# A change to a kernel

A Trainium2 kernel in raw Bass. Each change is traced through the code before it is run; then its result is given, and at the end why.

## The inputs

From the reference program:

~~~python
D_MODEL = 1024
BATCH = 1
SEQ = 256
DEPTH = 2
N_EVEN = (DEPTH + 1) // 2
N_ODD = DEPTH // 2
NORM_EPS = 1e-6
D_FF = 2816
CONV_WIDTH = D_MODEL // 2
CONV_GROUPS = 8
CONV_TAPS = 3
RWKV_WIDTH = D_MODEL - CONV_WIDTH
RWKV_HEAD = 64
RWKV_HEADS = RWKV_WIDTH // RWKV_HEAD
DECAY_RANK = 32
ICLR_RANK = 32
GATE_RANK = 96
RWKV_GN_EPS = 64e-5
RWKV_SHIFT_COLS = 3 * RWKV_WIDTH + DECAY_RANK + ICLR_RANK + GATE_RANK
EVEN_IN = 3 * CONV_WIDTH + RWKV_SHIFT_COLS
_RWKV_SPLITS = (RWKV_WIDTH, 2 * RWKV_WIDTH, 3 * RWKV_WIDTH,
                3 * RWKV_WIDTH + DECAY_RANK, 3 * RWKV_WIDTH + DECAY_RANK + ICLR_RANK)
MLA_HEADS = 8
Q_RANK = 384
KV_RANK = 256
NOPE_DIM = 128
ROPE_DIM = 64
V_DIM = 128
QK_DIM = NOPE_DIM + ROPE_DIM
ODD_IN = Q_RANK + KV_RANK + ROPE_DIM
ROPE_THETA = 10000.0
Q_BLOCK = 128
ATTN_SCALE = QK_DIM ** -0.5
DEPTH_2 = 1
CHUNK = 64
D_CONV = 512
CONV_WIDTH_2 = 31
N_HEADS = 8
HEAD_DIM = 64
D_ATTN = N_HEADS * HEAD_DIM
D_MIX = D_CONV + D_ATTN
EPS = 1e-6
def setup_inputs(seed=0):
    out = dict(first_inputs(seed))
    for name, value in second_inputs(seed + 1).items():
        if name != "x":
            out[name + "_2"] = value
    return out
def setup_inputs(seed=0):
    import zlib
    import numpy as np
    out = dict(_drawn_inputs(seed))
    spreads = {}
    factors = {'rwkv_w_up': 3.009,
     'rwkv_k_k': 4.663,
     'rwkv_k_a': 7.826,
     'rwkv_ln_w': 8.0,
     'rwkv_ln_b': 5.745,
     'mla_q_a_norm': 8.0,
     'mla_kv_a_norm': 8.0,
     'mla_q_norm': 8.0,
     'mla_k_norm': 8.0,
     'ffn1_norm_2': 3.399,
     'conv_b_2': 3.432,
     'conv_ln_b_2': 7.648,
     'out_norm_conv_2': 12.328,
     'ffn2_norm_2': 4.72,
     'mix_norm_2': 3.93,
     'conv_ln_g_2': 4.027,
     'out_norm_attn_2': 8.0}
    for name, (base, spread) in spreads.items():
        noise = np.random.default_rng([zlib.crc32(name.encode()), seed]).standard_normal(out[name].shape)
        drawn = base * np.exp(spread * noise) if base else spread * noise
        out[name] = __import__('jax').numpy.asarray(drawn.astype(out[name].dtype))
    for name, factor in factors.items():
        out[name] = (out[name] * factor).astype(out[name].dtype)
    return out
~~~

## The kernel

This version passes the check below. Parts that the changes do not touch are left out, as marked.

~~~python
from contextlib import ExitStack
import numpy as np
import concourse.bass as bass
from concourse import mybir
F32 = mybir.dt.float32
F32R = mybir.dt.float32r
I32 = mybir.dt.int32
ALU = mybir.AluOpType
ACT = mybir.ActivationFunctionType
X = mybir.AxisListType.X
P = 128
T = 256
D = 1024
KD = D // P
F_FF = 2816
NORM_EPS = 1e-6
GU, DN = 2048, 1024
# ... lines 18 to 38 left out
class Steps:
    def __init__(self, sem, names):
        self.sem, self.value, self.finished = sem, {n: i + 1 for i, n in enumerate(names)}, 0
        assert len(self.value) == len(names)
    def done(self, instruction, name):
        self.finished += 1
        assert self.value[name] == self.finished, (name, self.value[name], self.finished)
        instruction.then_inc(self.sem, 1)
# ... lines 47 to 49 left out
for _name, _n in (("ident", P), ("ones", P), ("head_ones", P), ("inv_freq", ROPE // 2),
# ... lines 51 to 53 left out
    CONST_COLS[_name] = slice(_at, _at + _n)
# ... lines 55 to 86 left out
for _name, _n in (("norms", NORMS * KD), ("conv_w", CONV_TAPS * 4), ("mu", 14), ("a0", 4),
# ... lines 88 to 90 left out
    PARAM_COLS[_name] = slice(_at, _at + _n)
# ... lines 92 to 184 left out
    f = list(rows(col(5 * RW, HEADS)))
    o = list(rows(a["w_out_2"][0]))
    o = o[4:] + o[:4]
    add(ag[0][0:4], ag[0][4:6])
    add(ag[0][6:8] + k[0:2], k[2:4])
    add(k[4:8], f)
    add(q[0:4], q[4:6])
    add(q[6:8] + ag[1][0:2], ag[1][2:4])
    add(ag[1][4:8], v[0:2])
    add(v[2:6], v[6:8])
    add(o[0:2], o[2:3])
    add(o[3:5], o[5:6])
    add(o[6:7], o[7:8])
    ffn2(a["ffn2_w13_2"], a["ffn2_w2_2"])
    units = np.stack(units)
    return np.ascontiguousarray(units[:, :, :GU]), np.ascontiguousarray(units[:, :, GU:])
def build(nc, units_gu, units_dn, x_in, positions, constants, params, low_rank, final_gain, out, stages=STAGES):
    first_pair, n_units = [], 0
    for kind in stages:
        first_pair.append(n_units // 2)
        n_units += UNITS[kind]
    last_unit = [2 * b + UNITS[k] for b, k in zip(first_pair, stages)]
    with ExitStack() as ctx:
        def sb(name, shape, dt=F32):
            return ctx.enter_context(nc.sbuf_tensor(name, shape, dt))
        def sem(name):
            return ctx.enter_context(nc.semaphore(name))
        raw_gu = sb("raw_gu", [P, 2, GU])
        raw_dn = sb("raw_dn", [P, 2, DN])
        gu_hi, gu_lo = sb("gu_hi", [P, 2, GU], F32R), sb("gu_lo", [P, 2, GU], F32R)
        dn_hi, dn_lo = sb("dn_hi", [P, 2, DN], F32R), sb("dn_lo", [P, 2, DN], F32R)
        x = sb("x", [P, 2, D])
        h_both = sb("h_both", [P, KD, 2, T], F32R)
        h_hi, h_lo = h_both[:, :, 0, :], h_both[:, :, 1, :]
        silu = sb("silu", [P, 2, T])
        act32 = sb("act32", [P, 2, T])
        act_hi, act_lo = sb("act_hi", [P, 2, T], F32R), sb("act_lo", [P, 2, T], F32R)
        sumsq, rstd, rstd_half = sb("sumsq", [P, 2]), sb("rstd", [P, 2]), sb("rstd_half", [P, 2])
        eps_col = sb("eps_col", [P, 3])
        cst = sb("cst", [P, CONSTS])
        par = sb("par", [P, PARAMS])
        lora = sb("lora", [P, 2, RW])
        SLOT = 1032
        arena = sb("arena", [P, 21, SLOT])
        small = sb("small", [P, 64])
        mla_stats = sb("mla_stats", [P, 104])
        xn = arena[:, 19:21, 0:D]
        gain_row = arena[:, 18, 0:D]
        rstd_diag = arena[:, 17, 0:T].rearrange("p (t n) -> p t n", t=2)
        rstd_row = arena[:, 17, T:2 * T]
        banks = ctx.enter_context(nc.psum_tensor("banks", [P, 8, 512], F32))
        def const(name, n=P):
            return cst[0:n, CONST_COLS[name]]
        def pcol(name, i=0, n=P, at=0):
            c = PARAM_COLS[name].start + i
            return par[at:at + n, c:c + 1]
        def c4(s):
            return arena[:, s, 0:4 * T].rearrange("p (j t) -> p j t", j=4)
        def flat(s, n=4 * T, m=P):
            return arena[0:m, s, 0:n]
        ident = const("ident")
        x_loaded = [sem("x_loaded_0"), sem("x_loaded_1")]
        ident_loaded, params_loaded = sem("ident_loaded"), sem("params_loaded")
        consts_loaded, gain_loaded = sem("consts_loaded"), sem("gain_loaded")
        quarters_summed = sem("quarters_summed")
        gu_landed = [sem("gu_landed_0"), sem("gu_landed_1")]
        dn_landed = [sem("dn_landed_0"), sem("dn_landed_1")]
# ... lines 252 to 259 stand in the diff
        xT_ready, h_hi_ready, h_lo_ready = sem("xT_ready"), sem("h_hi_ready"), sem("h_lo_ready")
        diag_ready, half_ready, row_summed, row_ready = (sem(n) for n in ("diag_ready", "half_ready", "row_summed",
                                                                          "row_ready"))
        eps_ready = sem("eps_ready")
        x_ready, stored = sem("x_ready"), sem("stored")
        first_gate_landed, first_gate = [sem("first_gate_landed_0"), sem("first_gate_landed_1")], sem("first_gate")
        ones_loaded, second_gate = sem("ones_loaded"), sem("second_gate")
        final_squares, final_bias, final_root = sem("final_squares"), sem("final_bias"), sem("final_root")
        gained_ready, final_ready = sem("gained_ready"), sem("final_ready")
        last_stored = sem("last_stored")
        GATE_HALF, UP_HALF = slice(0, D), slice(D, 2 * D)
        GATE_PARTS = slice(0, D // 2), slice(D // 2, D)
        def quarter(t, c):
            return x[:, t, c * 512:(c + 1) * 512]
        lo_half = arena[:, 16, 0:4 * T].rearrange("p (u i t) -> p u i t", u=2, i=2)
        def landed(eng, sems, pair, p):
            eng.wait_ge(sems[p], 16 * (pair + 1))
        def count(eng, s, value):
            if not isinstance(value, int) or value > 0:
                eng.wait_ge(s, value)
        def hi_gu(act, pair, p):
            landed(act, gu_landed, pair, p)
            count(act, gu_used, 2 * pair + p - 1)
            nc.scalar.copy(gu_hi[:, p, :], raw_gu[:, p, :]).then_inc(gu_hi_ready, 1)
        def load_dn(eng, pair, p):
            count(eng, dn_lo_ready, 2 * pair + p - 1)
            eng.dma_start(raw_dn[:, p, :], units_dn[bass.ds(2 * pair + p, 1), :, :].rearrange("a p n -> p (a n)")
                          ).then_inc(dn_landed[p], 16)
        def hi_dn(act, pair, p, n=DN):
            landed(act, dn_landed, pair, p)
            count(act, dn_used, 2 * pair + p - 1)
            nc.scalar.copy(dn_hi[:, p, 0:n], raw_dn[:, p, 0:n]).then_inc(dn_hi_ready, 1)
        def lo_gu(dve, pair, p):
            dve.wait_ge(gu_hi_ready, 2 * pair + p + 1)
            nc.vector.tensor_tensor(gu_lo[:, p, :], raw_gu[:, p, :], gu_hi[:, p, :].bitcast(F32),
                                    ALU.subtract).then_inc(gu_lo_ready, 1)
        def lo_dn(dve, pair, p, n=DN):
            dve.wait_ge(dn_hi_ready, 2 * pair + p + 1)
            count(dve, dn_lo_ready, 2 * pair + p)
            nc.vector.tensor_tensor(dn_lo[:, p, 0:n], raw_dn[:, p, 0:n], dn_hi[:, p, 0:n].bitcast(F32),
                                    ALU.subtract).then_inc(dn_lo_ready, 1)
        def lo_dn_pool(pool, pair, p, n=DN):
            pool.wait_ge(dn_hi_ready, 2 * pair + p + 1)
            count(pool, dn_lo_ready, 2 * pair + p)
            nc.gpsimd.tensor_tensor(dn_lo[:, p, 0:n], raw_dn[:, p, 0:n], dn_hi[:, p, 0:n].bitcast(F32),
                                    ALU.subtract).then_inc(dn_lo_ready, 1)
        def three_products(out, left, right, first, last, begun=None):
            pairs = ((left[0], right[0]), (left[0], right[1]), (left[1], right[0]))
            for i, (a, b) in enumerate(pairs):
                ins = nc.tensor.matmul(out, a, b, start=first and i == 0, stop=last and i == 2)
                if begun is not None and i == 0:
                    ins.then_inc(begun, 1)
            return ins
        SEAM = (("hi", 0), ("hi", 1), ("hi", 2), ("lo", 0), ("hi", 3), ("lo", 1), ("lo", 2), ("lo", 3))
        def part_of_h(pe, s, part, b):
            pe.wait_ge(h_hi_ready if part == "hi" else h_lo_ready, 4 * s + b + 1)
            return 2 * b, 2 * b + 1
        def high_products(out, w, h, first):
            nc.tensor.matmul(out, w[0], h, start=first, stop=False)
            return nc.tensor.matmul(out, w[1], h, start=False, stop=False)
        def rstds_before(s):
            return 2 * sum(k != "mla" for k in stages[:s])
        def first_bank(s):
            return 4 if s and stages[s - 1] == "mla" else 0
        def h_hi_act(act, s):
            for b in range(4):
                act.wait_ge(xT_ready, 4 * s + b + 1)
                for i in range(2):
                    k = 2 * b + i
                    ins = nc.scalar.activation(h_hi[:, k, :], banks[:, first_bank(s) + b, i * T:(i + 1) * T], ACT.Copy,
# ... lines 330 to 343 left out
                                 ).then_inc(rstd_ready, 1)
            act.wait_ge(rstd_ready, rstds_before(s) + 1)
            nc.scalar.activation(rstd[:, :], rstd[:, :], ACT.Exp, scale=-0.5).then_inc(rstd_ready, 1)
        def h_lo_dve(dve, s):
            for b in range(4):
                dve.wait_ge(h_hi_ready, 4 * s + b + 1)
                for i in range(2):
                    k = 2 * b + i
                    ins = nc.vector.scalar_tensor_tensor(
                        out=h_lo[:, k, :], in0=banks[:, first_bank(s) + b, i * T:(i + 1) * T],
                        scalar=pcol("norms", s * KD + k),
                        in1=h_hi[:, k, :].bitcast(F32), op0=ALU.mult, op1=ALU.subtract)
                ins.then_inc(h_lo_ready, 1)
        def gained_pe(pe, s):
            order = [(t, b) for t in range(2) for b in range(4)] if s == 0 else [(t, b) for b in range(4) for t in range(2)]
            for t, b in order:
                if s == 0:
                    pe.wait_ge(x_loaded[t], 16)
                elif b % 2 == 0:
                    pe.wait_ge(x_ready, 4 * s - 4 + 2 * t + b // 2 + 1)
                for i in range(2):
                    ins = nc.tensor.transpose(banks[:, first_bank(s) + b, i * T + t * P:i * T + (t + 1) * P],
                                              x[:, t, (2 * b + i) * P:(2 * b + i + 1) * P], ident)
                if t == 1:
                    ins.then_inc(xT_ready, 1)
        def rstd_row_dve(dve, s):
            dve.wait_ge(rstd_ready, rstds_before(s) + 2)
            nc.vector.tensor_scalar(rstd_half[:, :], rstd[:, :], 0.5, None, ALU.mult).then_inc(half_ready, 1)
            for t in range(2):
                ins = nc.vector.tensor_scalar(rstd_diag[:, t, :], ident, rstd[:, t:t + 1], None, ALU.mult)
            ins.then_inc(diag_ready, 1)
        def rstd_row_pe(pe, s):
            if s == 0:
                pe.wait_ge(ones_loaded, 16)
            pe.wait_ge(diag_ready, ffn_index(s) + 1)
            for t in range(2):
                ins = nc.tensor.matmul(banks[:, 7, t * P:(t + 1) * P], const("ones"), rstd_diag[:, t, :], start=True, stop=True)
            ins.then_inc(row_summed, 1)
        def rstd_row_act(act, s):
            act.wait_ge(row_summed, ffn_index(s) + 1)
            nc.scalar.copy(rstd_row, banks[:, 7, 0:T]).then_inc(row_ready, 1)
        def ffn_index(s):
            return sum(k == "ffn" for k in stages[:s])
        def add_to_x(dve, s):
            if s + 1 < len(stages) and stages[s] != "ffn":
                lo_gu(dve, first_pair[s + 1], 0)
            if stages[s] == "ffn":
                dve.wait_ge(half_ready, ffn_index(s) + 1)
            elif stages[s] == "fox":
                wait(dve, FX, "act", "rs_conv")
                wait(dve, FX, "dve", ("attn", 3))
            scale = rstd_half if stages[s] == "ffn" else FST["rs_conv"] if stages[s] == "fox" else None
            for t in range(2):
                for c in range(2):
                    if 2 * t + c < 3:
                        dve.wait_ge(quarters_summed, 3 * s + 2 * t + c + 1)
                    else:
                        dve.wait_ge(gu_used if stages[s] == "even" else dn_used, last_unit[s])
                    nc.vector.scalar_tensor_tensor(
                        out=x[:, t, c * 512:(c + 1) * 512], in0=banks[:, (0 if stages[s] == "mla" else 4) + 2 * t + c, :],
                        scalar=1.0 if scale is None else scale[:, t:t + 1],
                        in1=x[:, t, c * 512:(c + 1) * 512], op0=ALU.mult, op1=ALU.add).then_inc(x_ready, 1)
        FIRST_BOTH, LAST_BOTH = 2, FFN_UNITS - 2
        def both_before(f):
            return f // FFN_UNITS * (LAST_BOTH - FIRST_BOTH + 1) - FIRST_BOTH
        def ffn_act(act, pair, p, f, ahead, both=None, load=True):
            if load:
# ... lines 411 to 422 stand in the diff
            nc.scalar.copy(act_hi[:, p, :], act32[:, p, :]).then_inc(act_hi_ready, 1)
            if ahead and both is None:
                hi_gu(act, pair + 1, p)
        FIRST_UP_BANKS = (5, 3)
        SECOND_BANK = 2
        def seam_bank(s):
            return 4 - first_bank(s)
        def ffn_dve(dve, pair, p, f, ahead, both=None, bank=None, up_bank=None):
            if both is None:
                bank = 2 * p if bank is None else bank
                up_bank = bank if up_bank is None else up_bank
                dve.wait_ge(gu_used, 2 * pair + p + 1)
                nc.vector.tensor_tensor(silu[:, p, :], banks[:, bank, 0:T], rstd_row, ALU.mult).then_inc(gate_ready, 1)
                dve.wait_ge(silu_ready, f + 1)
# ... lines 437 to 447 stand in the diff
                dve.wait_ge(silu_ready, f + 1)
                dve.wait_ge(halves_added, 2 * both + 2)
                nc.vector.tensor_tensor(act32[:, p, :], silu[:, p, :], act32[:, p, :], ALU.mult).then_inc(act_ready, 1)
                lo_gu(dve, pair + 1, p)
            dve.wait_ge(act_hi_ready, f + 1)
            nc.vector.tensor_tensor(act_lo[:, p, :], act32[:, p, :], act_hi[:, p, :].bitcast(F32),
                                    ALU.subtract).then_inc(act_lo_ready, 1)
            if ahead and both is None:
                lo_gu(dve, pair + 1, p)
        def ffn_first_up(pe, s):
            pair, bank = first_pair[s], seam_bank(s)
            if s > 0:
                pe.wait_ge(gu_lo_ready, 2 * pair + 1)
            gate, up = banks[:, bank, 0:T], banks[:, FIRST_UP_BANKS[0] if s == 0 else bank, T:2 * T]
            def gate_part(part, b):
                if s == 0 and part == "hi" and b % 2 == 0:
                    pe.wait_ge(first_gate, b + 2)
                for k in part_of_h(pe, s, part, b):
                    w = slice(k * P, (k + 1) * P)
                    if part == "hi":
                        high_products(gate, (gu_hi[:, 0, w], gu_lo[:, 0, w]), h_hi[:, k, :], k == 0)
                    else:
                        nc.tensor.matmul(gate, gu_hi[:, 0, w], h_lo[:, k, :], start=False, stop=k == KD - 1)
            if s == 0:
                for part, b in (("hi", 0), ("hi", 1), ("hi", 2), ("hi", 3), ("lo", 0), ("lo", 1)):
                    gate_part(part, b)
                pe.wait_ge(gu_hi_ready, 1)
                for k in range(KD):
                    w = slice((KD + k) * P, (KD + k + 1) * P)
                    nc.tensor.matmul(up, gu_hi[:, 0, w], h_hi[:, k, :], start=k == 0, stop=False)
                for b in (2, 3):
                    gate_part("lo", b)
                for k in range(KD):
                    w = slice((KD + k) * P, (KD + k + 1) * P)
                    nc.tensor.matmul(up, gu_hi[:, 0, w], h_lo[:, k, :], start=False, stop=False)
                pe.wait_ge(gu_lo_ready, 1)
                for k in range(KD):
                    w = slice((KD + k) * P, (KD + k + 1) * P)
                    ins = nc.tensor.matmul(up, gu_lo[:, 0, w], h_hi[:, k, :], start=False, stop=k == KD - 1)
                ins.then_inc(gu_used, 1)
                return
            for part, b in SEAM:
                gate_part(part, b)
            for k in range(KD):
                w = slice((KD + k) * P, (KD + k + 1) * P)
                ins = three_products(up, (gu_hi[:, 0, w], gu_lo[:, 0, w]), (h_hi[:, k, :], h_lo[:, k, :]),
                                     k == 0, k == KD - 1)
            ins.then_inc(gu_used, 1)
        def high_first(s):
            return s == 0 or stages[s - 1] == "even"
        def second_up_high_first(pe, s):
            pair = first_pair[s]
            for side in range(2):
                if s == 0:
                    pe.wait_ge((second_gate, gu_hi_ready)[side], side + 1)
                else:
                    pe.wait_ge(gu_hi_ready, 2 * pair + 2)
                for k in range(KD):
                    w = slice((side * KD + k) * P, (side * KD + k + 1) * P)
                    sums = banks[:, (SECOND_BANK, FIRST_UP_BANKS[1])[side], side * T:(side + 1) * T]
                    nc.tensor.matmul(sums, gu_hi[:, 1, w], h_hi[:, k, :], start=k == 0, stop=False)
                    nc.tensor.matmul(sums, gu_hi[:, 1, w], h_lo[:, k, :], start=False, stop=False)
            pe.wait_ge(gu_lo_ready, 2 * pair + 2)
            for side in range(2):
                for k in range(KD):
                    w = slice((side * KD + k) * P, (side * KD + k + 1) * P)
                    sums = banks[:, (SECOND_BANK, FIRST_UP_BANKS[1])[side], side * T:(side + 1) * T]
# ... lines 515 to 537 stand in the diff
            for t in range(2):
                tok = slice(t * P, (t + 1) * P)
                for c in range(2):
                    w = slice(c * 512, (c + 1) * 512)
                    ins = three_products(banks[:, 4 + 2 * t + c, :], (act_hi[:, p, tok], act_lo[:, p, tok]),
                                         (dn_hi[:, p, w], dn_lo[:, p, w]), first, last)
                    if last and 2 * t + c < 3:
                        ins.then_inc(quarters_summed, 1)
            ins.then_inc(dn_used, 1)
        def ffn_number(s):
            return FFN_UNITS * sum(k == "ffn" for k in stages[:s])
        HALF = FFN_UNITS // 2
        FINAL_SS, FINAL_BIAS, FINAL_R = small[:, 52:56], small[:, 56:58], small[:, 58:60]
        x_gained = raw_gu[:, 0, 0:512]
        FINAL_X = 4 * len(stages)
        def final_root_act(act, t):
            act.wait_ge(final_bias, t + 1)
            act.wait_ge(final_squares, 2 * t + 2)
            nc.scalar.activation(FINAL_R[:, t:t + 1], FINAL_SS[:, 2 * t + 1:2 * t + 2], ACT.Ln, scale=1.0 / D,
                                 bias=FINAL_BIAS[:, t:t + 1]).then_inc(final_root, 1)
            act.wait_ge(final_root, 2 * t + 1)
            nc.scalar.activation(FINAL_R[:, t:t + 1], FINAL_R[:, t:t + 1], ACT.Exp, scale=-0.5).then_inc(final_root, 1)
        def final_act(act):
            nc.scalar.preload_act_table_set("natural_log_exp_and_others")
            def square(i):
                act.wait_ge(x_ready, FINAL_X - 3 + i)
                nc.scalar.activation(xn[:, i // 2, i % 2 * 512:(i % 2 + 1) * 512], quarter(i // 2, i % 2), ACT.Square,
                                     accum_out=FINAL_SS[:, i:i + 1]).then_inc(final_squares, 1)
            for i in range(3):
                square(i)
            final_root_act(act, 0)
            square(3)
            final_root_act(act, 1)
            act.wait_ge(gained_ready, 1)
            act.wait_ge(final_root, 4)
            nc.scalar.activation(quarter(1, 0), x_gained, ACT.Copy, scale=FINAL_R[:, 1:2]).then_inc(final_ready, 1)
            act.wait_ge(final_ready, 1)
            act.dma_start(out[:, 1, 0:512], quarter(1, 0)).then_inc(last_stored, 16)
            act.wait_ge(last_stored, 16)
        def final_pool(pool):
            for t in range(2):
                pool.wait_ge(final_squares, 2 * t + 1)
                nc.gpsimd.tensor_scalar(FINAL_BIAS[:, t:t + 1], FINAL_SS[:, 2 * t:2 * t + 1], 1.0 / D, NORM_EPS,
                                        ALU.mult, ALU.add).then_inc(final_bias, 1)
        def final_dve(dve):
            dve.wait_ge(gain_loaded, 16)
            dve.wait_ge(x_ready, FINAL_X)
            dve.wait_ge(gu_hi_ready, n_units - 1)
            dve.wait_ge(gu_lo_ready, n_units - 1)
            nc.vector.tensor_tensor(x_gained, quarter(1, 0), gain_row[:, 0:512], ALU.mult).then_inc(gained_ready, 1)
            def scaled(t, c):
                nc.vector.scalar_tensor_tensor(out=quarter(t, c), in0=quarter(t, c), scalar=FINAL_R[:, t:t + 1],
                                               in1=gain_row[:, c * 512:(c + 1) * 512], op0=ALU.mult, op1=ALU.mult
                                               ).then_inc(x_ready, 1)
            dve.wait_ge(final_root, 2)
            scaled(0, 0)
            scaled(0, 1)
            dve.wait_ge(final_root, 4)
            scaled(1, 1)
        def ffn_all_act(act, s):
            b, f = first_pair[s], ffn_number(s)
            if s == 0:
                h_hi_act(act, s)
                landed(act, gu_landed, 0, 0)
                nc.scalar.copy(gu_hi[:, 0, UP_HALF], raw_gu[:, 0, UP_HALF]).then_inc(gu_hi_ready, 1)
                for t in range(2):
                    squares_act(act, s, t, loaded=True)
                inverse_root_act(act, s)
                landed(act, gu_landed, 0, 1)
                nc.scalar.copy(gu_hi[:, 1, GATE_HALF], raw_gu[:, 1, GATE_HALF]).then_inc(second_gate, 1)
                act.wait_ge(second_gate, 1)
                nc.scalar.copy(gu_hi[:, 1, UP_HALF], raw_gu[:, 1, UP_HALF]).then_inc(gu_hi_ready, 1)
# ... lines 610 to 630 left out
        def ffn_all_dve(dve, s):
            b, f = first_pair[s], ffn_number(s)
            if s == 0:
                for i, part in enumerate(GATE_PARTS):
                    dve.wait_ge(first_gate_landed[i], 16)
                    nc.vector.tensor_copy(gu_hi[:, 0, part], raw_gu[:, 0, part]).then_inc(first_gate, 1)
                    dve.wait_ge(first_gate, 2 * i + 1)
                    nc.vector.tensor_tensor(gu_lo[:, 0, part], raw_gu[:, 0, part], gu_hi[:, 0, part].bitcast(F32),
# ... lines 639 to 643 left out
            else:
                if s == 0:
                    dve.wait_ge(gu_hi_ready, 1)
                    nc.vector.tensor_tensor(gu_lo[:, 0, UP_HALF], raw_gu[:, 0, UP_HALF], gu_hi[:, 0, UP_HALF].bitcast(F32),
                                            ALU.subtract).then_inc(gu_lo_ready, 1)
# ... lines 649 to 678 left out
        def ffn_all_pe(pe, s):
# ... lines 680 to 685 left out
            else:
                ffn_up(pe, b, 1, f + 1, both=False)
# ... lines 688 to 694 left out
            ffn_up(pe, b + 1 + i, 0, f + 2 + 2 * i, both=s + 1 < len(stages))
            ffn_down(pe, b + i, 1, f + 1 + 2 * i, False, False)
            ffn_up(pe, b + 1 + i, 1, f + 3 + 2 * i, both=False)
# ... lines 698 to 709 left out
        def gu_weights(pe, s, u):
            pair, p = unit(s, u)
            pe.wait_ge(gu_lo_ready, 2 * pair + p + 1)
            return lambda a, n: (gu_hi[:, p, a:a + n], gu_lo[:, p, a:a + n])
# ... lines 714 to 717 left out
        def channel_tile(out, w, base, m=P):
            for k in range(KD):
                ins = three_products(out, w(base + k * m, m), (h_hi[:, k, :], h_lo[:, k, :]), k == 0, k == KD - 1)
            return ins
        def part_used(eng, s, u, part):
            eng.wait_ge((gu_used, dn_used)[part], 2 * first_pair[s] + u + 1)
# ... lines 724 to 789 left out
        def rows64(g):
            return slice(64 * g, 64 * g + 64)
        def problem(g, j, m):
            return 8 * g + 2 * j + m
        def chunk_of(n):
            return slice(n * CHUNK, (n + 1) * CHUNK)
        QUADS = [(j, m, g, c) for j in range(4) for m in range(2) for g in range(2) for c in range(2)]
        EV = {}
        if "even" in stages:
            for eng, names in zip(("pe", "act", "dve", "pool"), even_names()):
                EV[eng] = Steps(sem(f"rwkv_{eng}_steps"), names)
        def after(eng, who, name):
            if who == "pe" and name[0] == "tile" and name[1] % 3:
                part_used(eng, stages.index("even"), name[1] // 3, name[1] % 3 - 1)
            else:
                eng.wait_ge(EV[who].sem, EV[who].value[name])
# ... lines 806 to 830 left out
        def even_act(act, s):
# ... lines 832 to 847 left out
            def copy_a(g, first):
                return cp(ga.rearrange("p (g b q) c -> p g b q c", g=2, b=2)[:, g, :, :, CHUNK:P],
                          two(first)[:, :, 0:256].rearrange("p b (q c) -> p b q c", c=CHUNK))
# ... lines 851 to 991 left out
            def conv_hi(a, b):
                for j in range(a, b):
                    after(act, "dve", ("y_conv", j))
                    done(cp(h_hi[:, j, :], c4(YC)[:, j, :]), ("conv_hi", j))
# ... lines 996 to 1007 left out
            for j in range(4):
                after(act, "dve", ("gated", j))
                done(cp(h_hi[:, 4 + j, :], c4(YS)[:, j, :]), ("y_hi", j))
# ... lines 1011 to 1015 left out
        def even_dve(dve, s):
# ... lines 1017 to 1204 left out
            for some in ((0, 1, 2), (3,)):
# ... lines 1206 to 1209 left out
                for j in some:
                    after(dve, "act", ("conv_hi", j))
                    done(tt(h_lo[:, j, :], c4(YC)[:, j, :], h_hi[:, j, :].bitcast(F32), ALU.subtract), ("conv_lo", j))
# ... lines 1213 to 1216 left out
            def y_lo(j):
                after(dve, "act", ("y_hi", j))
                done(tt(h_lo[:, 4 + j, :], y[:, j, :], h_hi[:, 4 + j, :].bitcast(F32), ALU.subtract), ("y_lo", j))
# ... lines 1220 to 1235 left out
        def even_pe(pe, s):
# ... lines 1237 to 1247 left out
            def tile(i, ks=range(KD)):
# ... lines 1249 to 1253 left out
                for k in ks:
                    ins = three_products(tile_place(i), w((DN if place == 1 else 0) + k * m, m), (h_hi[:, k, :], h_lo[:, k, :]),
                                         k == 0, k == KD - 1)
                if ks[-1] == KD - 1:
                    if place == 0:
                        done(ins, ("tile", i))
                    else:
                        ins.then_inc((gu_used, dn_used)[place - 1], 1)
                return ins
            def low_rank(name, first, a, b, i):
                for j in range(4):
                    ins = mm(banks[:, first + j // 2, (j % 2) * T:(j % 2 + 1) * T], lora[a:b, i, j * P:(j + 1) * P],
                             low(a, b, i), start=True, stop=True)
                done(ins, name)
            def over_heads(name, slot, first):
                for b in range(2):
                    ins = mm(banks[:, first + b, :], const("head_ones"), arena[:, slot, b * 512:(b + 1) * 512],
# ... lines 1271 to 1321 left out
            for part, b in SEAM:
                for k in part_of_h(pe, s, part, b):
                    hi, lo = w(k * P, P)
                    if part == "hi":
                        high_products(tile_place(0), (hi, lo), h_hi[:, k, :], k == 0)
                    else:
                        ins = mm(tile_place(0), hi, h_lo[:, k, :], start=False, stop=k == KD - 1)
# ... lines 1329 to 1419 left out
            U, W = slice(0, CHUNK), slice(CHUNK, P)
# ... lines 1421 to 1479 left out
            def row(k):
# ... lines 1481 to 1484 left out
                for t in range(2):
                    for c in range(2):
                        ins = three_products(banks[:, 4 + 2 * t + c, :],
                                             (h_hi[:, k, t * P:(t + 1) * P], h_lo[:, k, t * P:(t + 1) * P]),
# ... lines 1489 to 1492 left out
                if place:
                    ins.then_inc((gu_used, dn_used)[place - 1], 1)
                elif k == KD - 1:
                    ins.then_inc(gu_used, 1)
# ... lines 1497 to 1503 left out
        BLOCKS_Q = (slice(0, P), slice(P, 3 * P))
        def wait(eng, S, who, name):
            eng.wait_ge(S[who].sem, S[who].value[name])
        def stage_steps(kind, names):
            if kind not in stages:
                return {}
            return {eng: Steps(sem(f"{kind}_{eng}_steps"), n) for eng, n in names.items()}
# ... lines 1511 to 1572 left out
        positions_loaded = sem("positions_loaded")
# ... lines 1574 to 1579 left out
        def mla_pool_done(pool):
            def done(ins, name):
                MS["pool"].done(ins, name)
                pool.wait_ge(MS["pool"].sem, MS["pool"].finished)
# ... lines 1584 to 1676 left out
        def mla_act(act, s):
# ... lines 1678 to 1693 left out
            def hi_c(blocks, bank, at, gain):
                for i, j in enumerate(blocks):
                    ins = nc.scalar.activation(h_hi[:, j, :], banks[:, bank, (at + i) * T:(at + i + 1) * T], ACT.Copy,
# ... lines 1697 to 1726 left out
            def inverse_roots(n, g, bias):
# ... lines 1728 to 1733 left out
                both = of_heads[f"rs_{n}"][:, g, :, :]
                done(nc.scalar.activation(both, both, ACT.Exp, scale=-0.5), (f"rs_{n}", g))
# ... lines 1736 to 1767 left out
            def outputs(g, i):
                wait(act, MS, "pe", ("o", g, i))
                k = 4 * g + 2 * i
                done(cp(h_hi[:, k:k + 2, :], banks[:, k, :].rearrange("p (h t) -> p h t", h=2)), ("hi", g, i))
# ... lines 1772 to 1823 left out
        def mla_dve(dve, s):
# ... lines 1825 to 1840 left out
            def lo_c(blocks, bank, gain):
                for i, j in enumerate(blocks):
                    ins = stt(out=h_lo[:, j, :], in0=banks[:, bank, i * T:(i + 1) * T], scalar=gain[i],
                              in1=h_hi[:, j, :].bitcast(F32), op0=ALU.mult, op1=ALU.subtract)
# ... lines 1845 to 1889 left out
            def shifts(g, i):
                wait(dve, MS, "pe", ("scores", g, i))
                heads = slice(2 * i, 2 * i + 2)
# ... lines 1893 to 1901 left out
            def normalized(g, i):
                wait(dve, MS, "act", ("exp", g, i))
                heads = slice(2 * i, 2 * i + 2)
# ... lines 1905 to 1912 left out
            def outputs(g, i):
                wait(dve, MS, "act", ("hi", g, i))
                k = 4 * g + 2 * i
                done(tt(h_lo[:, k:k + 2, :], banks[:, k, :].rearrange("p (h t) -> p h t", h=2),
                        h_hi[:, k:k + 2, :].bitcast(F32), ALU.subtract), ("lo", g, i))
# ... lines 1918 to 1951 left out
        def mla_pe(pe, s):
            done = MS["pe"].done
            mm = nc.tensor.matmul
            tokens = lambda t: slice(t * P, (t + 1) * P)
            gained_pe(pe, s)
            def block(k, t):
                return h_hi[:, k, tokens(t)], h_lo[:, k, tokens(t)]
            def project(bank, k, w, base, n, first, last):
                for t in range(2):
                    ins = three_products(banks[:, bank + t, 0:n], block(k, t), w(base, n), k == first, k == last)
# ... lines 1962 to 1975 left out
            ins.then_inc(gu_used, 1)
# ... lines 1977 to 1999 left out
            ins.then_inc(gu_used, 1)
            def up(out, blocks, t, w, n, first=True, last=True):
                for i, (k, base) in enumerate(blocks):
                    ins = three_products(out, block(k, t), w(base, n), first and i == 0, last and i == len(blocks) - 1)
# ... lines 2004 to 2014 left out
            up(banks[:, 5, :], ((0, 0), (1, 512)), 1, w, 512).then_inc(gu_used, 1)
# ... lines 2016 to 2027 left out
            ins.then_inc(gu_used, 1)
# ... lines 2029 to 2050 left out
            def scores(g):
                wait(pe, MS, "act", ("kT", g, 1))
                wait(pe, MS, "dve", ("qT", g, 1))
                blocks_ = ((0, slice(0, P), BLOCKS_Q[0]), (1, slice(0, T), BLOCKS_Q[1]))
# ... lines 2055 to 2074 left out
            ins.then_inc(gu_used, 1)
# ... lines 2076 to 2105 left out
            def out_row(k, w, base, split=False):
                for t in range(2):
                    if split and t == 1:
                        wait(pe, MS, "dve", ("lo", 0, 1))
                    for c in range(2):
                        ins = three_products(banks[:, 2 * t + c, :], block(k, t), w(base + c * 512, 512), k == 0, k == KD - 1)
# ... lines 2112 to 2116 left out
            out_row(0, gu_weights(pe, s, 5), 2 * n, True).then_inc(gu_used, 1)
# ... lines 2118 to 2120 left out
            out_row(3, w, D).then_inc(gu_used, 1)
# ... lines 2122 to 2127 left out
            out_row(6, w, D).then_inc(gu_used, 1)
# ... lines 2129 to 2147 left out
        fox_mask, select_r = (act_hi[:, :, :].rearrange("p a t -> p (a t)")[:, c] for c in (slice(0, 3 * P), slice(3 * P, 3 * P + 8)))
        fox_ident, c_rows = (act_lo[:, :, :].rearrange("p a t -> p (a t)")[:, c] for c in (slice(0, P), slice(P, 4 * P)))
# ... lines 2150 to 2186 left out
        fox_consts, fox_mask_ready = sem("fox_consts"), sem("fox_mask_ready")
# ... lines 2188 to 2218 left out
        def fox_act(act, s):
# ... lines 2220 to 2270 left out
            def outputs(g):
                wait(act, FX, "pe", ("o", g))
                for jj in range(2):
                    j = 2 * g + jj
                    done(nc.scalar.activation(h_hi[:, 4 + j, :], banks[:, (6, 4)[g] + jj, 0:T], ACT.Copy,
# ... lines 2276 to 2347 left out
            for j in range(4):
                wait(act, FX, "act", ("silu", j // 2, j % 2))
                done(nc.scalar.activation(h_hi[:, j, :], z_ch[:, j, :], ACT.Copy, scale=pcol("out_conv", j)), ("hi_conv", j))
# ... lines 2351 to 2357 left out
        def fox_dve(dve, s):
# ... lines 2359 to 2371 left out
            def taps(i, first, last):
                for tap in range(first, last):
# ... lines 2374 to 2381 left out
            def shifts(g, i):
                wait(dve, FX, "pe", ("scores", g, i))
                heads = slice(2 * i, 2 * i + 2)
# ... lines 2385 to 2391 left out
            def reciprocals(g, i):
                wait(dve, FX, "act", ("exp", g, i))
                heads = slice(2 * i, 2 * i + 2)
                done(nc.vector.reciprocal(softmax_cols(g, "max")[:, heads, :], softmax_cols(g, "sum")[:, heads, :]),
                     ("recip", g, i))
            def outputs(g):
                for jj in range(2):
                    j = 2 * g + jj
                    wait(dve, FX, "act", ("hi_attn", j))
                    done(stt(out=h_lo[:, 4 + j, :], in0=banks[:, (6, 4)[g] + jj, 0:T], scalar=pcol("out_attn", j),
                             in1=h_hi[:, 4 + j, :].bitcast(F32), op0=ALU.mult, op1=ALU.subtract), ("lo_attn", j))
# ... lines 2403 to 2479 left out
            for j in range(4):
                wait(dve, FX, "act", ("hi_conv", j))
                done(stt(out=h_lo[:, j, :], in0=z_ch[:, j, :], scalar=pcol("out_conv", j), in1=h_hi[:, j, :].bitcast(F32),
# ... lines 2483 to 2492 left out
        def fox_pe(pe, s):
            done = FX["pe"].done
            mm = nc.tensor.matmul
            tokens = lambda t: slice(t * P, (t + 1) * P)
            gained_pe(pe, s)
            def block(k, t):
                return h_hi[:, k, tokens(t)], h_lo[:, k, tokens(t)]
            def project(bank, ks, w, base, n=512):
                for i, k in enumerate(ks):
                    for t in range(2):
                        ins = three_products(banks[:, bank + t, 0:n], block(k, t), w(base + i * n, n), k == 0, k == KD - 1)
# ... lines 2504 to 2535 left out
            ins.then_inc(gu_used, 1)
# ... lines 2537 to 2540 left out
            project(6, (0, 1), w, 1024).then_inc(gu_used, 1)
            turn_u(0)
            project(6, (2, 3), dn(1), 0).then_inc(dn_used, 1)
            project(6, (4, 5, 6, 7), gu(2), 0).then_inc(gu_used, 1)
# ... lines 2545 to 2551 left out
            project(4, (2, 3), w, 1024).then_inc(gu_used, 1)
# ... lines 2553 to 2561 left out
            project(6, (0, 1), w, 1024).then_inc(gu_used, 1)
# ... lines 2563 to 2565 left out
            def scores(g):
                for i in range(2):
# ... lines 2568 to 2575 left out
                    for q, keys, cols in ((0, slice(0, P), slice(0, P)), (1, slice(0, T), slice(P, 3 * P))):
# ... lines 2577 to 2597 left out
            def out_row(first_bank_, k, w, base, first, last):
                for t in range(2):
                    for c in range(2):
                        ins = three_products(banks[:, first_bank_ + 2 * t + c, :], block(k, t), w(base + c * 512, 512),
                                             first, last)
# ... lines 2603 to 2612 left out
            project(6, (4, 5, 6, 7), gu(5), 0).then_inc(gu_used, 1)
# ... lines 2614 to 2620 left out
            project(4, (4, 5), w, 1024).then_inc(gu_used, 1)
# ... lines 2622 to 2633 left out
            out_row(0, 5, w, D, False, False).then_inc(gu_used, 1)
# ... lines 2635 to 2666 left out
            out_row(4, 0, w, D, True, False).then_inc(gu_used, 1)
# ... lines 2668 to 2673 left out
            out_row(4, 2, gu(9), 0, False, False).then_inc(gu_used, 1)
# ... lines 2675 to 2679 left out
        def _(sp):
            for t in range(2):
                sp.dma_start(x[:, t, :], x_in[:, t, :]).then_inc(x_loaded[t], 16)
            def load_gu(pair, p):
                count(sp, gu_lo_ready, 2 * pair + p - 1)
# ... lines 2685 to 2695 left out
            def gate_and_up(first, end):
                with sp.Fori(first, end) as pair:
                    load_gu(pair, 0)
                    load_gu(pair, 1)
            for s, (kind, base) in enumerate(zip(stages, first_pair)):
                end = base + UNITS[kind] // 2
                if s == 0:
                    gate_and_up(1, 5)
                    rest = slice(CONST_COLS["ones"].stop, CONSTS)
# ... lines 2705 to 2801 left out
~~~

## The check

Each version is built for the chip and then run in the instruction-level simulator with its race detector on. The run must end, and the outputs must be finite and agree with the reference within bounds. A version can fail by a data race, a semaphore race, a deadlock, NaN or inf, wrong values, a read of memory that it has not written, or a refusal by the build. The simulator fills memory that was never written with NaN and refuses most reads of bytes that still belong to an earlier tile. The race detector takes semaphore waits and drains, with what follows from them, as order. Queue order serves between TensorE's matmuls and transposes, except in the row-tile case below; on another engine it does not order a compute instruction's write after an earlier compute instruction's read, whatever the distance. It also counts as data races, when nothing orders them, two engines on one PSUM bank and 32-partition quadrant, reads included; two matmuls from different row tiles of one tiling mode into one bank and quadrant; and two Pool instructions in which different Q7 cores both read or both write the same 16 partitions, the cores being counted from each operand's start partition. A wait on an engine's compute instruction covers its earlier compute instructions. Most reads of SBUF or PSUM bytes last written under another tensor's name are refused, padding included.

## Change 1, to the kernel above

~~~diff
--- before.py
+++ after.py
@@ -252,8 +252,8 @@
         gu_hi_ready, gu_lo_ready = sem("gu_hi_ready"), sem("gu_lo_ready")
         dn_hi_ready, dn_lo_ready = sem("dn_hi_ready"), sem("dn_lo_ready")
         gu_used, dn_used = sem("gu_used"), sem("dn_used")
-        gate_ready, gate_summed, lo_copied, halves_added = (sem(n) for n in ("gate_ready", "gate_summed", "lo_copied",
-                                                                             "halves_added"))
+        gate_ready, half_summed, gate_summed, lo_copied, halves_added = (
+            sem(n) for n in ("gate_ready", "half_summed", "gate_summed", "lo_copied", "halves_added"))
         silu_ready, act_ready = sem("silu_ready"), sem("act_ready")
         act_hi_ready, act_lo_ready = sem("act_hi_ready"), sem("act_lo_ready")
         squares_ready, rstd_ready = sem("squares_ready"), sem("rstd_ready")
@@ -411,12 +411,12 @@
                 load_dn(act, pair + p, 1 - p)
             hi_dn(act, pair, p)
             if both is not None:
-                act.wait_ge(gate_summed, both + 1)
+                act.wait_ge(half_summed, 2 * both + 1)
                 nc.scalar.copy(lo_half[:, p, 0, :], banks[:, 2 * p, T:2 * T]).then_inc(lo_copied, 1)
             act.wait_ge(gate_ready, f + 1)
             nc.scalar.activation(silu[:, p, :], silu[:, p, :], ACT.Silu).then_inc(silu_ready, 1)
             if both is not None:
-                act.wait_ge(gu_used, 2 * pair + p + 1)
+                act.wait_ge(half_summed, 2 * both + 2)
                 nc.scalar.copy(lo_half[:, p, 1, :], banks[:, 2 * p + 1, T:2 * T]).then_inc(lo_copied, 1)
                 hi_gu(act, pair + 1, p)
             act.wait_ge(act_ready, f + 1)
@@ -437,11 +437,13 @@
                 nc.vector.tensor_tensor(act32[:, p, :], silu[:, p, :], banks[:, up_bank, T:2 * T],
                                         ALU.mult).then_inc(act_ready, 1)
             else:
+                dve.wait_ge(gate_summed, both + 1)
                 dve.wait_ge(lo_copied, 2 * both + 1)
                 nc.vector.tensor_tensor(silu[:, p, :], banks[:, 2 * p, 0:T], lo_half[:, p, 0, :],
                                         ALU.add).then_inc(halves_added, 1)
                 dve.wait_ge(halves_added, 2 * both + 1)
                 nc.vector.tensor_tensor(silu[:, p, :], silu[:, p, :], rstd_row, ALU.mult).then_inc(gate_ready, 1)
+                dve.wait_ge(gu_used, 2 * pair + p + 1)
                 dve.wait_ge(lo_copied, 2 * both + 2)
                 nc.vector.tensor_tensor(act32[:, p, :], banks[:, 2 * p + 1, 0:T], lo_half[:, p, 1, :],
                                         ALU.add).then_inc(halves_added, 1)
@@ -515,23 +517,39 @@
                     ins = nc.tensor.matmul(sums, gu_lo[:, 1, w], h_hi[:, k, :], start=False, stop=k == KD - 1)
             ins.then_inc(gu_used, 1)
         def ffn_up(pe, pair, p, f, both=True):
+            if both:
+                ffn_up_joined(pe, pair, p, f)
+                return
             pe.wait_ge(gu_lo_ready, 2 * pair + p + 1)
             count(pe, act_ready, f - 1)
             for side in range(2):
                 for k in range(KD):
                     w = slice((side * KD + k) * P, (side * KD + k + 1) * P)
-                    if both:
-                        nc.tensor.matmul(banks[:, 2 * p + side, :], gu_hi[:, p, w],
-                                         h_both[:, k, :, :].rearrange("p i t -> p (i t)"), start=k == 0, stop=False)
-                        ins = nc.tensor.matmul(banks[:, 2 * p + side, 0:T], gu_lo[:, p, w], h_hi[:, k, :], start=False,
-                                               stop=k == KD - 1)
-                    else:
-                        ins = three_products(banks[:, 2 * p, side * T:(side + 1) * T],
-                                             (gu_hi[:, p, w], gu_lo[:, p, w]), (h_hi[:, k, :], h_lo[:, k, :]),
-                                             k == 0, k == KD - 1)
-                if both and side == 0:
-                    ins.then_inc(gate_summed, 1)
+                    ins = three_products(banks[:, 2 * p, side * T:(side + 1) * T],
+                                         (gu_hi[:, p, w], gu_lo[:, p, w]), (h_hi[:, k, :], h_lo[:, k, :]),
+                                         k == 0, k == KD - 1)
             ins.then_inc(gu_used, 1)
+        def high_weights(p, side, first=True):
+            for k in range(KD):
+                w = slice((side * KD + k) * P, (side * KD + k + 1) * P)
+                ins = nc.tensor.matmul(banks[:, 2 * p + side, :], gu_hi[:, p, w],
+                                       h_both[:, k, :, :].rearrange("p i t -> p (i t)"), start=first and k == 0,
+                                       stop=not first and k == KD - 1, skip_group_check=not first)
+            return ins
+        def low_weights(p, side, first=False):
+            for k in range(KD):
+                w = slice((side * KD + k) * P, (side * KD + k + 1) * P)
+                ins = nc.tensor.matmul(banks[:, 2 * p + side, 0:T], gu_lo[:, p, w], h_hi[:, k, :], start=first and k == 0,
+                                       stop=not first and k == KD - 1, skip_group_check=first)
+            return ins
+        def ffn_up_joined(pe, pair, p, f):
+            pe.wait_ge(gu_hi_ready, 2 * pair + p + 1)
+            count(pe, act_ready, f - 1)
+            high_weights(p, 0).then_inc(half_summed, 1)
+            pe.wait_ge(gu_lo_ready, 2 * pair + p + 1)
+            low_weights(p, 0).then_inc(gate_summed, 1)
+            high_weights(p, 1).then_inc(half_summed, 1)
+            low_weights(p, 1).then_inc(gu_used, 1)
         def ffn_down(pe, pair, p, f, first, last):
             pe.wait_ge(dn_lo_ready, 2 * pair + p + 1)
             pe.wait_ge(act_lo_ready, f + 1)
~~~

### Trace

1. The hunks, in order.
 - Semaphores: adds `half_summed` beside `gate_ready`, `gate_summed`, `lo_copied` and `halves_added`.
 - `ffn_act`: the two copies into `lo_half[:, p, 0/1, :]`, from banks 2p and 2p+1 columns T:2T, now wait on `half_summed` at 2*both+1 and 2*both+2. They used to wait on `gate_summed` and `gu_used`.
 - `ffn_dve`: the joined branch gains waits on `gate_summed` at both+1 and on `gu_used` at 2*pair+p+1.
 - `ffn_up`: the joined form moves to `ffn_up_joined`, made of `high_weights` (512 columns, `gu_hi`) and `low_weights` (columns 0:T, `gu_lo`). The first wait becomes `gu_hi_ready`, and `gu_lo_ready` comes after the first eight matmuls.

2. Semaphore arithmetic for `half_summed`. Each joined unit increments it twice, once after `high_weights(p, 0)` and once after `high_weights(p, 1)`. Joined unit 0 gives 1 and 2, unit 1 gives 3 and 4, and unit n gives 2n+1 and 2n+2. The ACT waits are 2*both+1 and 2*both+2, which match. `gate_summed` still rises once per unit and `gu_used` still once per unit. Only PE increments these three in the joined path, in program order. The counts are consistent.

3. Could the new form deadlock? PE waits for `gu_hi_ready` at 2*pair+p+1. That comes from `hi_gu(act, pair, p)`, which ACT issues in an earlier unit. `gu_lo_ready` at 2*pair+p+1 comes from `lo_gu(dve, pair, p)`, which DVE issues in an earlier `ffn_dve`. Then PE runs to `gu_used` with no wait on `lo_copied`. ACT needs `half_summed`, and DVE needs `gate_summed`, `lo_copied` and `gu_used`; PE's three are produced without waiting on the consumer of the same unit, and the second `lo_copied` waits for DVE's `gate_ready`, which needs only the first. The printed lines show no cycle.

4. Accumulation flags. For side 0, `high_weights(p, 0)` has `first=True`: `start` at k=0 and `stop=False` throughout. `low_weights(p, 0)` has `first=False`: `start=False` and `stop` at k=7. By the Trainium skill's page on PSUM, the first matmul clears the bits of the whole 2 KiB bank and then sets them for its output columns. It writes all 512 columns, so k=1..7 add on all 512 and the low products add onto columns 0:T. The sum is hi·hi + lo·hi in 0:T and hi·lo in T:2T, as before with only the order changed. The values are right if nothing disturbs the bank.

5. Operands. A `high_weights` output is [128, 512] fp32, exactly one bank. The moving operand is `h_both[:, k]` flattened to 512 columns and the weights are 128 columns, the same as the removed lines used. `skip_group_check` is `False` on every call printed. Nothing in these operands is newly illegal.

6. Does the first ACT copy overlap PE in one bank? Take joined unit with both=0, p=0. PE issues eight matmuls into `banks[:, 0, :]`, and the eighth carries `half_summed` to 1. PE then meets `pe.wait_ge(gu_lo_ready, 2 * pair + p + 1)` and issues `low_weights(p, 0)`: eight matmuls into `banks[:, 0, 0:T]`, the eighth raising `gate_summed` to 1. ACT passes `act.wait_ge(half_summed, 2 * both + 1)` at 1 and runs `nc.scalar.copy(lo_half[:, p, 0, :], banks[:, 2 * p, T:2 * T])`, a read of bank 0 columns 256:512 on all 128 partitions. The columns are disjoint from the low products, but the bank and all four quadrants are the same.

7. Is there a line that orders the two? It would have to make PE wait for the copy before the low products. The copy signals `lo_copied`, and its only waits are in `ffn_dve`. The one PE wait between the groups is on `gu_lo_ready` at 2*pair+p+1, whose increment is that unit's own `lo_gu`. DVE issues that before this unit's `ffn_dve` body, so before `dve.wait_ge(lo_copied, 2 * both + 1)`. It therefore implies nothing about the copy. In the other direction, ACT would need `gate_summed`, which is exactly the wait that the diff moved to DVE. No order exists either way.

8. The old order for comparison. `gate_summed` followed the last matmul of side 0, after which PE went to bank 2p+1, so ACT's read of bank 2p met no PE write. Now the read begins with up to eight matmuls of 256 columns still due in the bank. The Trainium skill's page on PSUM says a TensorE write and a ScalarE read in one bank and quadrant collide even at disjoint columns, that the hardware does not arbitrate, and that guarding must be by bank and quadrant. The detector counts the same.

9. Second copy. `high_weights(p, 1)` raises `half_summed` to 2 and `low_weights(p, 1)` follows at once in bank 2p+1 with no wait at all. ACT waits for `gate_ready` and `silu_ready`'s instruction first, then `half_summed` at 2, and reads `banks[:, 2 * p + 1, T:2 * T]`. `gate_ready` needs `gate_summed`, which precedes the low products of side 1. So this pair is unordered as well. A middle unit with both=5, p=1 repeats both cases in banks 2 and 3 with waits 11 and 12, and the last joined unit does likewise.

10. DVE's reads. The sum for `silu` reads bank 2p after `gate_summed` and after `lo_copied`, so it follows both PE's last write and ACT's read. The `act32` sum reads bank 2p+1 after `gu_used` and `lo_copied`. Both are covered by the added waits.

11. The `gu_used` wait removed from ACT also guarded the overwrite of `gu_hi[:, p, :]`. `hi_gu(act, pair + 1, p)` counts `gu_used` to 2*(pair+1)+p-1 = 2*pair+p+1, the same value, so that reuse stays closed. On DVE, `lo_gu(dve, pair + 1, p)` overwrites `gu_lo[:, p]` after the newly added `gu_used` wait. Bank reuse by a later unit goes through `count(pe, act_ready, f - 1)`; with f two higher, that is the older unit's `act_ready`, which follows both `lo_copied` waits. That is closed too.

12. Weighing. Counts, sums and weight reuse hold. The ACT read of bank 2p against PE's low products in that bank is unordered in every joined unit, and the bank 2p+1 pair is a second instance. The first is met in the first joined unit. On nearly any schedule it is a real overlap, since PE goes on without waiting for ACT. The forecast is a data race of the PSUM bank kind.

Verdict before the run: it fails with a data race (chance of passing: 3 in 100).

### Result

The version failed with a data race.

~~~text
PsumBankConflict: PSUM bank conflict (core 0): Activation READ(banks) and the earlier PE WRITE(banks) both use PSUM bank 0, partitions 0-31, and nothing orders them: the earlier instruction is PE instruction #142 and engine Activation is only synchronized with PE instructions through #134.
Prior Instruction I-4371 :  PE Matmult out=[dt.float32@banks_set:[[4096, 128], [1, 256]]] in=[dt.float32r@h_both_set+3584:[[4096, 128], [1, 256]], dt.float32r@gu_lo_set+896:[[4096, 128], [1, 128]]] start_tensor_calc=False stop_tensor_calc=True tile_size=(128, 128) tile_position=(0, 0)  update:S[gate_summed]++1
Current Instruction I-835 : ACT TensorCopy wait:S[half_summed]>=R[Activation_tmp_832] out=[dt.float32@arena_set+16512:[[21672, 128], [1, 256]]] in=[dt.float32@banks_set+256:[[4096, 128], [1, 256]]]  update:S[lo_copied]++1
~~~

## Trying a fix

Steps 6 and 7 already found this fault. PE #142 is the last `low_weights(p, 0)` product in bank 0; #134, eight matmuls earlier, ends `high_weights(p, 0)` and is all that `half_summed` covers. ACT must wait for `gate_summed`, and for `gu_used` in step 9's second copy.

~~~diff
--- before.py
+++ after.py
@@ -253,6 +253,6 @@
         dn_hi_ready, dn_lo_ready = sem("dn_hi_ready"), sem("dn_lo_ready")
         gu_used, dn_used = sem("gu_used"), sem("dn_used")
-        gate_ready, half_summed, gate_summed, lo_copied, halves_added = (
-            sem(n) for n in ("gate_ready", "half_summed", "gate_summed", "lo_copied", "halves_added"))
+        gate_ready, gate_summed, lo_copied, halves_added = (
+            sem(n) for n in ("gate_ready", "gate_summed", "lo_copied", "halves_added"))
         silu_ready, act_ready = sem("silu_ready"), sem("act_ready")
         act_hi_ready, act_lo_ready = sem("act_hi_ready"), sem("act_lo_ready")
@@ -412,10 +412,10 @@
             hi_dn(act, pair, p)
             if both is not None:
-                act.wait_ge(half_summed, 2 * both + 1)
+                act.wait_ge(gate_summed, both + 1)
                 nc.scalar.copy(lo_half[:, p, 0, :], banks[:, 2 * p, T:2 * T]).then_inc(lo_copied, 1)
             act.wait_ge(gate_ready, f + 1)
             nc.scalar.activation(silu[:, p, :], silu[:, p, :], ACT.Silu).then_inc(silu_ready, 1)
             if both is not None:
-                act.wait_ge(half_summed, 2 * both + 2)
+                act.wait_ge(gu_used, 2 * pair + p + 1)
                 nc.scalar.copy(lo_half[:, p, 1, :], banks[:, 2 * p + 1, T:2 * T]).then_inc(lo_copied, 1)
                 hi_gu(act, pair + 1, p)
@@ -546,8 +546,8 @@
             pe.wait_ge(gu_hi_ready, 2 * pair + p + 1)
             count(pe, act_ready, f - 1)
-            high_weights(p, 0).then_inc(half_summed, 1)
+            high_weights(p, 0)
             pe.wait_ge(gu_lo_ready, 2 * pair + p + 1)
             low_weights(p, 0).then_inc(gate_summed, 1)
-            high_weights(p, 1).then_inc(half_summed, 1)
+            high_weights(p, 1)
             low_weights(p, 1).then_inc(gu_used, 1)
         def ffn_down(pe, pair, p, f, first, last):
~~~

Each ACT copy now follows the last PE write to its bank, and `act_ready` still guards reuse by a later unit. PE keeps the new early start on `gu_hi_ready`, with `gu_lo_ready` needed only before the low products. The remaining risk is that early start: an operand or bank formerly protected through `gu_lo_ready` in a left-out caller. The printed counts close both, and no wait of PE on ACT's copy is added, so a pass is likely. Chance of passing: 91 in 100.

The patched version passed the check.

The run confirms that both copies are now ordered and that the early `gu_hi_ready` start passes in the simulator; no chip ran it. It cures the fault but gives up ACT's copies during the low products. As to order alone, "ACT must wait" is too strong: a PE wait on `lo_copied` could also order them. "The printed counts close both" claims more than the printed lines show, since the callers of the joined units are partly left out; for them the passing run, in the simulator, is the evidence. DVE's two added waits are now implied by `lo_copied`.

## Why change 1 failed

The Trainium skill's PSUM page decides it: a TensorE write and a ScalarE read in one bank and quadrant at the same time collide even at disjoint columns, and the colliding read can return wrong data. Before the change, `gate_summed` and `gu_used`, each on the last matmul into its bank, protected the copies. A chip would likely be harmed too (not run).

The trace in hindsight. The forecast before the first run was right; steps 6 and 7 decided it. The values 11 and 12 in step 9 and the count in step 11 recount correctly. Step 12's "On nearly any schedule it is a real overlap" goes beyond the lines: for the first pair ACT may come to its copy only after PE's low products. The race needs only the missing order.

Step 3 rested partly on left-out lines for who splits the weights of the first joined units; the pass of the patched version, which keeps the `gu_hi_ready` start, settles that in the simulator. Step 9's second pair is not named by the message, and its repair was not tested alone; by the code it is closed because that copy waits for `gu_used` again.

To carry over. When a consumer's wait is moved to an earlier matmul of a PSUM group, check that no later matmul still writes the same bank and quadrant, even in other columns, before the consumer's read is done.
